# A change to a kernel

A Trainium2 kernel in raw Bass. Each change is traced through the code before it is run; then its result is given, and at the end why.

## The inputs

From the reference program:

~~~python
D_MODEL = 1024
BATCH = 1
SEQ = 256
DEPTH = 2
GRID_W = 64
ROPE_THETA = 10000.0
NORM_EPS = 1e-6
Q_BLOCK = 128
GDN_HEADS = 4
GDN_DK = 128
GDN_DV = 128
GDN_CONV = 5
GDN_CHUNK = 64
DIFF_HEADS = 4
DIFF_DQK = 64
DIFF_DV = 2 * DIFF_DQK
GQA_HEADS = 8
GQA_KV = 2
GQA_DH = 64
N_BRANCH = 3
GDN_W = GDN_HEADS * GDN_DV
DIFF_W = DIFF_HEADS * DIFF_DV
GQA_W = GQA_HEADS * GQA_DH
GDN_QKV = GDN_HEADS * (2 * GDN_DK + GDN_DV)
IN_SIZES = (
    GDN_QKV,
    GDN_W,
    2 * GDN_HEADS,
    2 * GDN_HEADS,
    DIFF_HEADS * 2 * DIFF_DQK,
    DIFF_HEADS * 2 * DIFF_DQK,
    DIFF_W,
    GQA_HEADS * GQA_DH,
    GQA_KV * GQA_DH,
    GQA_KV * GQA_DH,
    N_BRANCH * D_MODEL,
)
IN_COLS = sum(IN_SIZES)
N_GROUPS = 4
EXPERTS_PER_GROUP = 8
N_EXPERTS = N_GROUPS * EXPERTS_PER_GROUP
TOPK = 2
EXPERT_FF = 512
MOE_BLOCK = 256
kernel_name = 'hybrid_gdn_diff_axialgqa_hiermoe_encoder'
~~~

The reference program's inputs, by name, type and shape:

~~~text
x: float32 [1, 256, 1024]
attn_norm_w: float32 [2, 1024]
w_in: float32 [2, 1024, 7440]
gdn_conv_w: float32 [2, 5, 1536]
gdn_a_log: float32 [2, 2, 4]
gdn_dt_bias: float32 [2, 2, 4]
gdn_norm_w: float32 [2, 128]
diff_lambda: float32 [2, 4, 64]
diff_norm_w: float32 [2, 128]
gqa_q_norm_w: float32 [2, 64]
gqa_k_norm_w: float32 [2, 64]
w_branch_a: float32 [2, 512, 1024]
w_branch_b: float32 [2, 512, 1024]
w_branch_c: float32 [2, 512, 1024]
w_out: float32 [2, 1024, 1024]
ffn_norm_w: float32 [2, 1024]
router_group_w: float32 [2, 1024, 4]
router_group_b: float32 [2, 4]
router_expert_w: float32 [2, 1024, 32]
router_expert_b: float32 [2, 32]
expert_w_gate: float32 [2, 32, 1024, 512]
expert_w_up: float32 [2, 32, 1024, 512]
expert_w_down: float32 [2, 32, 512, 1024]
final_norm_w: float32 [1024]
~~~

## The kernel

This version passes the check below. Parts that the changes do not touch are left out, as marked.

~~~python
import concourse.bass as bass
from concourse import mybir
from contextlib import ExitStack
import math
F32 = mybir.dt.float32
F32R = mybir.dt.float32r
BF16 = mybir.dt.bfloat16
I32 = mybir.dt.int32
ALU = mybir.AluOpType
ACT = mybir.ActivationFunctionType
AX = mybir.AxisListType
P = 128
D_MODEL = 1024
SEQ = 256
NT = SEQ // P
KC = D_MODEL // P
EPS = 1e-6
HEADS = 4
DH = 128
TAPS = 5
N_EXPERTS = 32
N_GROUPS = 4
PER_GROUP = 8
FF = 512
CAP = 32
ROUTER = 8 + 32
ROUNDS = SEQ // CAP
SETS = 3
JOBS = 48
LEVELS = 5
SCALE = 64 ** -0.5
C_Q, C_Z, C_BA, C_DQ, C_DK, C_DV, C_CQ, C_CKV, C_GATE = 0, 1536, 2048, 2064, 2576, 3088, 3600, 4112, 4368
RING = 6
UNITS = 5
U_CQ, U_CKV, U_DQ, U_DK, U_DV, U_GQ, U_GK, U_GV, U_Z = range(9)
ORDER = (2, 1, 0)
U_GATE0, U_BRANCH, U_GATE1 = (9, 12, 15), (11, 14, 17), (10, 13, 16)
U_OUT = 18
N_FIXED = 20
K_IDENT, K_ONES, K_UF, K_UB, K_SF, K_SB = (128 * n for n in range(6))
K_FIRST = 768
K_LEVEL = K_FIRST + 2 * 32
K_SAME = K_LEVEL + 2 * (LEVELS - 1) * 64
K_UNIT = K_SAME + HEADS
K_COSD = K_UNIT + 32
K_SIND, K_COSG, K_SING = K_COSD + 128, K_COSD + 256, K_COSD + 384
K_IOTA = K_COSD + 512
K_LAM = K_IOTA + SEQ
K_THR = K_LAM + 4
K_HALF = K_THR + 8
K_INDEX = K_HALF + 16
K_ALL = K_INDEX + 1
# ... lines 53 to 79 left out
    def rope(pos, dim):
        inv = np.float32(1.0) / np.power(np.float32(10000.0), np.arange(0, dim, 2, dtype=np.float32) / np.float32(dim))
        ang = pos.astype(np.float32)[:, None] * inv[None, :].astype(np.float32)
        cos, sin = np.cos(ang), np.sin(ang)
        return np.concatenate([cos, cos], 1), np.concatenate([-sin, sin], 1)
# ... lines 85 to 100 left out
def encoder_trunk(nc, x, attn_norm_w, w_in, gdn_conv_w, gdn_a_log, gdn_dt_bias, gdn_norm_w, diff_lambda, diff_norm_w,
# ... lines 102 to 107 left out
    def sb(name, cols, dt=F32):
        start_of[name] = (nc.sbuf_base + 31) // 32 * 32
        return top.enter_context(nc.sbuf_tensor(name, [P, cols], dt))
    def rounded(name, tensor, at, *dims):
        t = nc.alloc_sbuf_tensor_at(name, [P, math.prod(dims)], F32R, offset=start_of[tensor] + 4 * at)
        return view(t, 0, *dims)
# ... lines 114 to 124 left out
    ps = [top.enter_context(nc.psum_tensor(f"ps{i}", [P, 512], F32)) for i in range(8)]
    def view(t, at, *dims):
        n = math.prod(dims)
        v = t[:, at:at + n]
        if len(dims) == 1:
            return v
        names = "abcd"[:len(dims)]
        return v.rearrange(f"p ({' '.join(names)}) -> p {' '.join(names)}", **dict(zip(names, dims)))
    ident = cst[:, K_IDENT:K_IDENT + P]
    ones = cst[:, K_ONES:K_ONES + P]
    cum = [cst[:, K_UF:K_UF + P], cst[:, K_UB:K_UB + P]]
    strict = [cst[:, K_SF:K_SF + P], cst[:, K_SB:K_SB + P]]
    def level(direction, n):
        at = K_LEVEL + (direction * (LEVELS - 1) + n - 1) * 64
        return cst[:, at:at + 64].rearrange("p (a n) -> p a n", a=HEADS)
# ... lines 140 to 142 left out
    X = view(x_sb, 0, NT, D_MODEL)
    HT = view(hT, 0, KC, SEQ)
    XN = view(xn, 0, NT, D_MODEL)
    p_at = [0]
    def param(*dims):
        v = view(par, p_at[0], *dims)
        p_at[0] += math.prod(dims)
        return v
# ... lines 151 to 164 left out
    def tiny(*dims):
        v = view(small, s_at[0], *dims)
        s_at[0] += math.prod(dims)
        return v
# ... lines 169 to 188 left out
    idx = top.enter_context(nc.sbuf_tensor("idx", [P, NT * 8], mybir.dt.uint32))
    idx3 = idx[:, :].rearrange("p (t k) -> p t k", t=NT)
    exact = top.enter_context(nc.sbuf_tensor("exact", [P, 3 * P], BF16))
# ... lines 192 to 203 left out
    jobtab = top.enter_context(nc.sbuf_tensor("jobtab", [P, 2 * JOBS], I32))[:, :].rearrange("p (a j) -> p a j", a=2)
# ... lines 205 to 220 left out
    QT, KT = view(arena, 8960, HEADS, SEQ), view(arena, 9984, HEADS, SEQ)
    yb, yc = view(xn, 0, NT, 512), view(xn, 1024, NT, 512)
    LT = view(arena, 0, 4, HEADS, P)
    INT = view(arena, 2048, 4, HEADS, P)
    DI = view(arena, 4096, 4, HEADS, P)
    DT = view(arena, 6144, 4, HEADS, P)
    E = view(arena, 11040, 4, HEADS, P)
    LTm, DIm, DTm = view(arena, 0, 16, P), view(arena, 4096, 16, P), view(arena, 6144, 16, P)
    XBD = view(arena, 6144, 16, 64)
    LTA, LTO = view(arena, 7168, 16, 32), view(arena, 7680, 16, 32)
    XTB = view(arena, 8192, 4, 4, 32)
    XA, XTA = view(arena, 11040, 16, 32), view(arena, 11552, 16, 32)
    YBD = view(arena, 12064, 4, 256)
    YM = view(arena, 11040, 8, 64)
# ... lines 235 to 239 left out
    SPARE = (RING - 1) * 4096
# ... lines 241 to 265 left out
    def slot(u):
        return ring[:, (u % UNITS) * 4096:(u % UNITS + 1) * 4096]
    def expert_slot(n):
        return ring[:, n * 4096:(n + 1) * 4096] if n < RING else view(arena, 3872 + (n - RING) * 4096, 4096)
    def unit8(u):
        return slot(u).rearrange("p (c n) -> p c n", c=8)
    def bcast(ap, shape):
        return ap.broadcast_to(shape)
    names = {}
    def sem(name):
        if name not in names:
            names[name] = top.enter_context(nc.semaphore(name))
        return names[name]
    def sem_again(name, old):
        names[name] = sem(old)
        return names[name]
# ... lines 282 to 289 left out
    def cleared(pool, *stages):
        for name in names:
            if name.startswith(stages):
                pool.sem_clear(names[name])
    p_columns, p_early, p_late = sem("column_params_landed"), sem("early_params_landed"), sem("late_params_landed")
    def units_of(n):
        return len(range(n, N_FIXED, UNITS))
    def unit_landed(eng, l, u):
        eng.wait_ge(landed[u % UNITS], 16 * (l * units_of(u % UNITS) + u // UNITS + 1))
# ... lines 299 to 320 left out
    def last_unit(n):
        return max(u for u in range(N_FIXED) if u % UNITS == n)
    def load_early(sp, l):
        one = slice(l, l + 1)
        for dst, src in (
            (convrows[0:60], gdn_conv_w[one].rearrange("o k (c p) -> (o k c) p", p=P)),
            (convrows[60:68], attn_norm_w[one].rearrange("o (c p) -> (o c) p", p=P)),
            (convrows[68:76], ffn_norm_w[one].rearrange("o (c p) -> (o c) p", p=P)),
        ):
            sp.dma_start(dst, src).then_inc(p_columns, 16)
    def load_more(sp, l):
        one = slice(l, l + 1)
        for dst, src in (
            (qn_w, gqa_q_norm_w[one].broadcast_to([P, 64])),
            (kn_w, gqa_k_norm_w[one].broadcast_to([P, 64])),
            (wba, w_in[one, :, C_BA:C_BA + 16].rearrange("o (c p) n -> p (o c) n", c=KC)),
        ):
            sp.dma_start(dst, src).then_inc(p_early, 16)
# ... lines 339 to 353 left out
    def load_expert(sp, l, e, n):
        if n % 3 < 2:
            w = (expert_w_gate, expert_w_up)[n % 3].rearrange("l e (p c) f -> (l e) p c f", c=KC)
            dst = (tenth[:, :] if n == 3 * SETS else expert_slot(n)).rearrange("p (o c f) -> p o c f", o=1, c=KC)
        else:
            w = expert_w_down.rearrange("l e (p c) d -> (l e) p c d", c=4)
            dst = expert_slot(n).rearrange("p (o c d) -> p o c d", o=1, c=4)
        src = w[bass.ds(l * N_EXPERTS + e, 1)].rearrange("o p c f -> p o c f")
        sp.dma_start(dst, src).then_inc(m_land[n], 16)
    def chain(eng, s):
        count = [0]
        def link(ins):
            count[0] += 1
            ins.then_inc(s, 1)
            eng.wait_ge(s, count[0])
        return link
    def root_asker(v, asked, given):
        count = [0]
        def ask(ins):
            count[0] += 1
            ins.then_inc(asked, 1)
        def got():
            v.wait_ge(given, count[0])
        return ask, got
    def roots(pool, asked, given, args):
        for n, a in enumerate(args):
            pool.wait_ge(asked, n + 1)
            half = cst[:, K_HALF:K_HALF + math.prod(a.shape[1:])]
            if len(a.shape) == 3:
                half = half.rearrange("p (t h) -> p t h", t=a.shape[1])
            pool.tensor_tensor(a, a, half, ALU.pow).then_inc(given, 1)
    z_sq, z_asked, z_root, z_w, z_out, z_y = (sem("z_" + n) for n in ("squares", "root_asked", "root", "gain", "stored", "y"))
    s_x, s_ident, s_cst = (top.enter_context(nc.semaphore(n)) for n in ("x_landed", "identity_landed", "constants_landed"))
    m_x = sem("m_x_written")
    a_squares, a_asked, a_root, a_spread, a_turned, a_convt, a_gain, a_ht = (
        sem("a_" + n) for n in ("squares", "root_asked", "root", "root_spread", "turned", "columns_turned", "gain", "hT"))
    a_banks, spread = ps[4:8], ps[3][:, 0:SEQ]
    b_hh, b_hl, b_hlp, b_hi, b_lo, b_used = (sem("b_" + n) for n in ("hT_high", "hT_low", "hT_low_pool", "w_high", "w_low", "w_used"))
    b_free, b_rope, b_turned, b_out = sem("b_free"), sem("b_rope"), sem("b_turned"), sem("b_out")
    b_chain, b_sq, b_ba, b_asked, b_root = sem("b_chain"), sem("b_squares"), sem("b_ba"), sem("b_root_asked"), sem("b_root")
    streamed_b = (U_CQ, U_CKV, U_DQ, U_DK, U_DV)
    items = [(u, t) for u in streamed_b for t in range(NT)]
    roped = 8
    chunks_b = [(u, j, 256 if u == U_CKV else 512) for u in streamed_b for j in range(KC)]
    used_at.update({u: (b_used, KC * (n + 1)) for n, u in enumerate(streamed_b)})
    def product_done(i):
        return b_used, KC * (i // NT + 1)
    def x_ready(eng, l):
        if l == 0:
            eng.wait_ge(s_x, 16)
        else:
            eng.wait_ge(m_x, 4)
    def project_sync(sp, l):
        if l == 0:
            sp.dma_start(cst[:, 0:P], consts[:, 0:P]).then_inc(s_ident, 16)
            sp.dma_start(cst[:, K_HALF:K_ALL], consts[:, K_HALF:K_ALL]).then_inc(s_ident, 16)
            sp.dma_start(X, x.rearrange("b (t p) d -> p (b t) d", p=P)).then_inc(s_x, 16)
            load_early(sp, l)
            load_unit(sp, l, 0)
            sp.dma_start(cst[:, P:K_HALF], consts[:, P:K_HALF]).then_inc(s_cst, 16)
            load_more(sp, l)
            for u in range(1, UNITS):
                load_unit(sp, l, u)
            load_late(sp, l)
        for u in range(UNITS, UNITS + 5):
            load_unit(sp, l, u)
        sp.wait_ge(s_cst, 16)
        sp.wait_ge(p_late, 16 * 10 * (l + 1))
    def project_tensor(pe, l):
        pe.wait_ge(s_ident, 32)
        x_ready(pe, l)
        for c in range(KC):
            for t in range(NT):
                ins = pe.transpose(a_banks[c // 2][:, (c % 2) * SEQ + t * P:(c % 2) * SEQ + (t + 1) * P],
                                   X[:, t, c * P:(c + 1) * P], ident)
            if c % 2:
                ins.then_inc(a_turned, 1)
            if c == 3:
                pe.wait_ge(p_columns, 16 * 3 * (l + 1))
                pe.transpose(ps[2][:, 0:76], convrows[0:76], ident[0:76, 0:76]).then_inc(a_convt, 1)
        pe.wait_ge(a_root, 1)
        for t in range(NT):
            ins = pe.matmul(spread[:, t * P:(t + 1) * P], bcast(rstd[:, t:t + 1], [P, P]), ident, start=True, stop=True)
        ins.then_inc(a_spread, 1)
        def heads(i):
            pe.wait_ge(b_rope, i + 1)
            if i >= 2:
                pe.wait_ge(b_out, i - 1)
            for j in range(2 if items[i][0] == U_CKV else HEADS):
                ins = pe.transpose(ps[4 + i % 2][:, j * P:(j + 1) * P], rope_b[:, i % 2, j * P:(j + 1) * P], ident)
            ins.then_inc(b_turned, 1)
        for q, (u, c, cols) in enumerate(chunks_b):
            n = q // KC
            if c == 0 and n >= 2:
                pe.wait_ge(b_free, 2 * n - 2)
            if q < KC:
                pe.wait_ge(*((b_hl, c // 2 + 1) if c < 4 else (b_hlp, c // 2 - 1)))
            pe.wait_ge(b_lo, q + 1)
            w, w_low = b_w_hi[:, q % 4, 0:cols], w_lo[u % UNITS][:, c * 512:c * 512 + cols]
            for t in range(NT):
                bank, tok = ps[(2 * n + t) % 4][:, 0:cols], slice(t * P, (t + 1) * P)
                pe.matmul(bank, HT_hi[:, c, tok], w, start=(c == 0), stop=False)
                pe.matmul(bank, HT_hi[:, c, tok], w_low, start=False, stop=False)
                ins = pe.matmul(bank, b_HT_lo[:, c, tok], w, start=False, stop=(c == KC - 1))
            ins.then_inc(b_used, 1)
            if q == KC - 1:
                pe.wait_ge(p_early, 16 * 3 * (l + 1))
                for t in range(NT):
                    for cc in range(KC):
                        ins = pe.matmul(ps[6][:, t * 16:(t + 1) * 16], HT[:, cc, t * P:(t + 1) * P], wba[:, cc],
                                        start=(cc == 0), stop=(cc == KC - 1))
                ins.then_inc(b_ba, 1)
            if c == KC - 1 and n >= 1:
                for t in range(NT):
                    heads(2 * (n - 1) + t)
    def project_scalar(act, l):
        def squares_of(i):
            act.wait_ge(*product_done(i))
            if i >= 2:
                act.wait_ge(b_rope, i - 1)
            n = 512 if items[i][0] == U_CQ else 128
            act.activation(squares[:, i % 2, 0:n], ps[i % 4][:, 0:n], ACT.Square).then_inc(b_sq, 1)
        def heads_out(i):
            u, t = items[i]
            dst = {U_DQ: dqT, U_DK: dkT, U_CQ: cqT, U_CKV: ckT}[u]
            nh = 2 if u == U_CKV else HEADS
            act.wait_ge(b_turned, i + 1)
            act.activation(dst[:, :, t * P:(t + 1) * P],
                           ps[4 + i % 2][:, 0:nh * P].rearrange("p (j q) -> p j q", j=nh), ACT.Copy).then_inc(b_out, 1)
        def high(j):
            act.wait_ge(a_ht, j + 1)
            act.activation(HT_hi[:, 2 * j:2 * j + 2], HT[:, 2 * j:2 * j + 2], ACT.Copy).then_inc(b_hh, 1)
        def w_high(q):
            u, c, cols = chunks_b[q]
            if c == 0:
                unit_landed(act, l, u)
            if q >= 4:
                act.wait_ge(b_used, q - 3)
            act.activation(b_w_hi[:, q % 4, 0:cols], unit8(u)[:, c, 0:cols], ACT.Copy).then_inc(b_hi, 1)
        x_ready(act, l)
        act.activation(junk[:, 0], X[:, 0], ACT.Square, accum_out=ss[:, 0:1]).then_inc(a_squares, 1)
        if l:
            w_high(0)
            w_high(1)
            high(0)
            high(1)
        else:
            high(0)
            w_high(0)
            high(1)
            w_high(1)
        w_high(2)
        high(2)
        w_high(3)
        high(3)
        for q, (u, c, cols) in enumerate(chunks_b):
            n = q // KC
            if q >= 4:
                w_high(q)
            if c == 3:
                for t in range(NT):
# ... lines 515 to 582 left out
        def scaled(j):
            v.wait_ge(a_turned, j + 1)
            for c in (2 * j, 2 * j + 1):
                ins = v.scalar_tensor_tensor(HT[:, c], a_banks[j][:, (c % 2) * SEQ:(c % 2 + 1) * SEQ], g_attn[:, c:c + 1], spread_sb,
                                             ALU.mult, ALU.mult)
            ins.then_inc(a_ht, 1)
        def low(j):
            v.wait_ge(b_hh, j + 1)
            v.tensor_tensor(b_HT_lo[:, 2 * j:2 * j + 2], HT[:, 2 * j:2 * j + 2], HT_hi[:, 2 * j:2 * j + 2].bitcast(F32),
                            ALU.subtract).then_inc(b_hl, 1)
        def w_low(q):
            u, c, cols = chunks_b[q]
            v.wait_ge(b_hi, q + 1)
            v.tensor_tensor(w_lo[u % UNITS][:, c * 512:c * 512 + cols], unit8(u)[:, c, 0:cols], b_w_hi[:, q % 4, 0:cols].bitcast(F32),
                            ALU.subtract).then_inc(b_lo, 1)
# ... lines 598 to 645 left out
        def _(sp):
            project_sync(sp, 0)
        @block.tensor
        def _(pe):
            project_tensor(pe, 0)
        @block.scalar
        def _(act):
            project_scalar(act, 0)
        @block.vector
        def _(v):
            project_vector(v, 0)
        @block.gpsimd
        def _(pool):
            project_pool(pool, 0)
    for l in range(depth):
# ... lines 661 to 666 left out
        STEPS = 8
# ... lines 668 to 672 left out
        def filled(kind, g):
            return fills_at[kind, g, 1] + 1
# ... lines 675 to 682 left out
        EARLY = 16
        used_at.update({u: (f_used, q + 1) for u, q in ended.items()})
        def chunk(u, j, low=False):
            at = (j % 4) * 1024 + j // 4 * 512 if u in U_BRANCH else j * 512
            return (w_lo[u % UNITS] if low else slot(u))[:, at:at + 512]
        def high_of(q):
            if q >= EARLY:
                return w_hi[:, q % 4]
            return early_w_hi[:, q % 4] if q < 8 else early_w_hi[:, 2 + q % 2]
        tok = (qtok, ktok, vtok)
        used_at.update({U_GQ + g: (d_fill, filled("proj", g)) for g in range(3)})
        with nc.Block() as block:
            @block.sync
            def _(sp):
                for u in range(UNITS + 5, UNITS + 8):
                    load_unit(sp, l, u)
            @block.tensor
            def _(pe):
                def scores(s):
                    if s >= 2:
                        pe.wait_ge(c_exp, s - 1)
                    for t in range(NT):
                        for m in range(2):
                            half = slice(64 * m, 64 * m + 64)
                            q, k = (dqT[half, s], dkT[half, s]) if s < 4 else (cqT[half, s - 4], ckT[half, (s - 4) // 2])
                            ins = pe.matmul(ps[2 * (s % 2) + m][:, t * SEQ:(t + 1) * SEQ], q[:, t * P:(t + 1) * P], k,
                                            start=True, stop=True)
                    ins.then_inc(c_score, 1)
                def turn(s, m, f):
                    pe.wait_ge(c_prob, s + 1)
                    if f:
                        pe.wait_ge(c_pT, f)
                    for t in range(NT):
                        for kt in range(NT):
                            ins = pe.transpose(ps[4][:, kt * SEQ + t * P:kt * SEQ + (t + 1) * P],
                                               probs[:, s % 2, m, t, kt * P:(kt + 1) * P], ident)
                    ins.then_inc(c_turned, 1)
                def weighted(s, m, f):
# ... lines 721 to 732 left out
                def fill(kind, g, w):
# ... lines 734 to 745 left out
                    elif kind == "tok":
                        pe.wait_ge(d_silu, g + 1)
                        for h in range(HEADS):
                            ins = pe.transpose(bank[:, h * DH:(h + 1) * DH], conv[:, g % 2, h, w * P:(w + 1) * P], ident)
                    else:
                        pe.wait_ge(d_norm, g + 1)
                        for h in range(HEADS):
                            ins = pe.transpose(bank[:, h * P:(h + 1) * P], tok[g][:, w, h], ident)
                    ins.then_inc(d_fill, 1)
                scores(0)
# ... lines 756 to 778 left out
                def exps(s):
                    act.wait_ge(c_max, s + 1)
                    if s >= 2:
                        act.wait_ge(c_turned, first_fill[s - 1])
                    for m in range(2):
                        for t in range(NT):
                            ins = act.activation(probs[:, s % 2, m, t], ps[2 * (s % 2) + m][:, t * SEQ:(t + 1) * SEQ], ACT.Exp,
                                                 bias=nmx[:, s % 2, 2 * m + t:2 * m + t + 1], scale=SCALE,
                                                 accum_out=rsum[:, s % 2, 2 * m + t:2 * m + t + 1])
                    ins.then_inc(c_exp, 1)
# ... lines 789 to 803 left out
                def silu(g):
                    act.wait_ge(d_conv, 2 * g + 2)
                    act.activation(conv[:, g % 2], conv[:, g % 2], ACT.Silu).then_inc(d_silu, 1)
                def square(g):
                    act.wait_ge(d_empty, filled("tok", g))
                    act.activation(conv_flat[:, g % 2], tok[g].rearrange("p t h d -> p (t h d)"),
                                   ACT.Square).then_inc(d_sq, 1)
# ... lines 811 to 842 left out
                def maxima(s):
                    v.wait_ge(c_score, s + 1)
                    for m in range(2):
                        ins = v.tensor_reduce(mx[:, s % 2, 2 * m:2 * m + 2],
                                              ps[2 * (s % 2) + m][:, :].rearrange("p (t k) -> p t k", t=NT), AX.X, ALU.max)
                    link(ins)
                    v.tensor_scalar(nmx[:, s % 2], mx[:, s % 2], -SCALE, None, ALU.mult).then_inc(c_max, 1)
# ... lines 850 to 877 left out
                def l2norm(g):
                    v.wait_ge(d_sq, g + 1)
                    link(v.tensor_reduce(qss, conv_flat[:, g % 2].rearrange("p (t h d) -> p t h d", t=NT, h=HEADS), AX.X, ALU.add))
                    ask(v.tensor_scalar(qrs, qss, EPS, None, ALU.add))
                    got()
                    if g == 0:
                        link(v.tensor_scalar(qrs, qrs, DH ** -0.5, None, ALU.mult))
                    v.tensor_tensor(tok[g], tok[g], bcast(qrs.unsqueeze(3), [P, NT, HEADS, DH]), ALU.mult).then_inc(d_norm, 1)
# ... lines 886 to 925 left out
            def _(pool):
                cleared(pool, "h_", "f_", "m_", "expert_landed")
                roots(pool, d_asked, d_root, [qrs, qrs])
                pool.wait_ge(d_fill, filled("proj", 2))
                for j in range(4):
                    pool.tensor_tensor(HT_lo[:, 2 * j:2 * j + 2], HT[:, 2 * j:2 * j + 2], HT_hi[:, 2 * j:2 * j + 2].bitcast(F32),
                                       ALU.subtract).then_inc(f_hl, 1)
# ... lines 933 to 947 left out
        def heads3(bank):
            return bank[:, :].rearrange("p (h i) -> p h i", h=HEADS)
        def per_head(cols):
            return bcast(cols.unsqueeze(2), [P, HEADS, P])
        def columns(m, direction, n):
            return m.rearrange("p m (b a s) -> p m b a s", a=2, s=1 << n)[:, :, :, direction]
        def quarter(n):
            return slice(32 * n, 32 * n + 32)
        def half_of(d):
            return slice(8 * d, 8 * d + 8)
        def first_second(d, p):
            return 2 * p + d, 2 * p + 1 - d
        def all_heads(m):
            return bcast(m.unsqueeze(1), [P, HEADS, P])
        with nc.Block() as block:
            @block.tensor
            def _(pe):
# ... lines 965 to 1002 left out
                def turned(n, d):
                    pe.wait_ge(e_xa, 2 * (n - 1) + d + 1)
                    if n > 1:
                        pe.wait_ge(e_xt, 2 * (n - 2) + d + 1)
                    for G in (2 * d, 2 * d + 1):
                        for h in range(HEADS):
                            ins = pe.matmul(t_at[d][quarter(h), (G % 2) * P:(G % 2 + 1) * P], XA[:, 4 * G + h], ident, start=True, stop=True)
                    ins.then_inc(e_t, 1)
                def y_of(n, d):
                    pe.wait_ge(e_xb, 2 * (n - 1) + d + 1)
                    if n < LEVELS:
                        pe.wait_ge(e_xb_dve, 2 * (n - 1) + d + 1)
                    for G in (2 * d, 2 * d + 1):
                        for h in range(HEADS):
                            ins = pe.matmul(y_at[d][quarter(h), (G % 2) * 64:(G % 2 + 1) * 64], (LTA if n < LEVELS else LTO)[:, 4 * G + h],
                                            XBD[:, 4 * G + h], start=True, stop=True)
                    ins.then_inc(e_y, 1)
                def z_of(n, d):
                    pe.wait_ge(e_ym, 2 * (n - 1) + d + 1)
                    pe.wait_ge(e_xt, 2 * (n - 1) + d + 1)
                    for G in (2 * d, 2 * d + 1):
                        for b in range(4):
                            ins = pe.matmul(z_at[d][quarter(b), (G % 2) * 64:(G % 2 + 1) * 64], XTB[:, G, b], YBD[:, G, b * 64:(b + 1) * 64],
                                            start=True, stop=True)
                    ins.then_inc(e_z, 1)
# ... lines 1028 to 1061 left out
                for G in range(4):
                    for h in range(HEADS):
                        ins = pe.transpose(tbank[G][:, h * P:(h + 1) * P], DI[:, G, h], ident)
                    ins.then_inc(e_t6, 1)
                dense(9)
# ... lines 1067 to 1116 left out
                def early_high(q):
                    u, j = chunks[q]
                    if j == 0:
                        unit_landed(act, l, u)
                    if q >= 8:
                        act.wait_ge(f_used, q - 1)
                    elif q >= 4:
                        act.wait_ge(f_used, q - 3)
                    act.activation(high_of(q), chunk(u, j), ACT.Copy).then_inc(f_hi, 1)
# ... lines 1126 to 1137 left out
                def spread(n, d):
                    act.wait_ge(e_xa, 2 * (n - 1) + d + 1)
                    for b in range(2):
                        ins = act.activation(XBD[quarter(b), half_of(d), 16 * b:16 * b + 16].rearrange("p m (b s) -> p m b s", s=1 << n),
                                             columns(XA[quarter(b), half_of(d)], d, n), ACT.Copy)
                    ins.then_inc(e_xb, 1)
                def turned_out(n, d):
                    act.wait_ge(e_t, 2 * (n - 1) + d + 1)
                    act.activation(XTB[:, 2 * d:2 * d + 2], t_at[d][:, 0:2 * P].rearrange("p (g b i) -> p g b i", g=2, b=4), ACT.Copy).then_inc(e_xt, 1)
# ... lines 1147 to 1191 left out
                def early_low(q):
                    u, j = chunks[q]
                    pool.wait_ge(f_hi, q + 1)
                    pool.tensor_tensor(chunk(u, j, low=True), chunk(u, j), high_of(q).bitcast(F32), ALU.subtract).then_inc(f_lo, 1)
# ... lines 1196 to 1223 left out
            def _(v):
# ... lines 1225 to 1246 left out
                def spread(n, d):
                    v.wait_ge(e_xa, 2 * (n - 1) + d + 1)
                    for b in (2, 3):
                        ins = v.tensor_copy(XBD[quarter(b), half_of(d), 16 * b:16 * b + 16].rearrange("p m (b s) -> p m b s", s=1 << n),
                                            columns(XA[quarter(b), half_of(d)], d, n))
                    ins.then_inc(e_xb_dve, 1)
# ... lines 1253 to 1264 left out
                for n in range(1, LEVELS + 1):
# ... lines 1266 to 1282 left out
                    if n < LEVELS:
# ... lines 1284 to 1290 left out
                        G = n - 1
# ... lines 1292 to 1314 left out
                for d in range(2):
                    t = 1 - d
                    G = 2 * d + t
# ... lines 1318 to 1330 left out
        with nc.Block() as block:
            @block.sync
            def _(sp):
                for u in range(UNITS + 8, N_FIXED):
                    load_unit(sp, l, u)
                for n in range(3):
                    sp.wait_ge(*used_at[last_unit(n)])
                    load_expert(sp, l, 0, n)
                load_expert(sp, l, 1, RING - 1)
            @block.tensor
            def _(pe):
                def turn(src, banks):
                    for h in range(HEADS):
                        for t in range(NT):
                            ins = pe.transpose(banks[h // 2][:, (h % 2) * SEQ + t * P:(h % 2) * SEQ + (t + 1) * P],
                                               src[:, t, h * P:(h + 1) * P], ident)
                    ins.then_inc(f_t, 1)
                def product(u):
# ... lines 1349 to 1390 left out
                def high(y):
                    n = ORDER.index(y)
                    act.wait_ge(f_t, n + 1)
                    for j in range(2):
                        ins = act.activation(yT_hi[y][:, 2 * j:2 * j + 2].rearrange("p h t -> p (h t)"), yT_banks[y][j][:, :],
                                             ACT.Copy, scale=gains[y])
                    ins.then_inc(f_yh, 1)
                def gates(k, n):
                    act.wait_ge(f_used, ended[(U_GATE0, U_GATE1)[n][k]] + 1)
                    for t in range(NT):
                        i = 4 * k + 2 * n + t
                        if i >= 4:
                            act.wait_ge(f_m, i - 3)
                        act.activation(sig[:, i % 4], ps[4 + 2 * n + t][:, :], ACT.Sigmoid).then_inc(f_sig, 1)
                def silu_z():
                    act.activation(zs, zs, ACT.Silu).then_inc(f_zs, 1)
                def squares():
                    act.activation(ysq_a, oa.rearrange("p t h e -> p (t h e)"), ACT.Square).then_inc(f_sq, 1)
# ... lines 1409 to 1429 left out
                def low(y):
                    n = ORDER.index(y)
                    v.wait_ge(f_yh, n + 1)
                    for j in range(2):
                        part = slice(2 * j, 2 * j + 2)
                        ins = v.scalar_tensor_tensor(yT_lo[y][:, part].rearrange("p h t -> p (h t)"), yT_banks[y][j][:, :], gains[y],
                                                     yT_hi[y][:, part].rearrange("p h t -> p (h t)"), ALU.mult, ALU.subtract)
                    ins.then_inc(f_yl, 1)
                def root_b():
                    v.wait_ge(f_sq_b, 1)
                    link(v.tensor_reduce(yss[:, 0:8], ysq.rearrange("p (g e) -> p g e", e=DH), AX.X, ALU.add))
                    v.tensor_tensor(ndl, n_diff, cst[:, K_LAM + 2 * l + 1:K_LAM + 2 * l + 2], ALU.mult)
                    ask(v.tensor_scalar(yrs[:, 0:8], yss[:, 0:8], 1.0 / DH, EPS, ALU.mult, ALU.add))
                def norm_b():
                    got()
                    v.tensor_tensor(yb.rearrange("p t (h e) -> p (t h) e", h=HEADS), yb.rearrange("p t (h e) -> p (t h) e", h=HEADS),
                                    bcast(yrs[:, 0:8].unsqueeze(2), [P, 8, DH]), ALU.mult).then_inc(f_yn, 1)
                def root_a():
                    v.wait_ge(f_sq, 1)
                    link(v.tensor_reduce(yss[:, 8:16], ysq_a.rearrange("p (g e) -> p g e", e=DH), AX.X, ALU.add))
                    ask(v.tensor_scalar(yrs[:, 8:16], yss[:, 8:16], 1.0 / DH, EPS, ALU.mult, ALU.add))
                def norm_a():
                    got()
                    v.tensor_tensor(oa.rearrange("p t h e -> p (t h) e"), oa.rearrange("p t h e -> p (t h) e"),
                                    bcast(yrs[:, 8:16].unsqueeze(2), [P, 8, DH]), ALU.mult).then_inc(f_on, 1)
                def gated_a():
                    v.wait_ge(f_zs, 1)
                    v.wait_ge(f_on, 1)
                    v.tensor_tensor(oa.rearrange("p t h e -> p (t h e)"), oa.rearrange("p t h e -> p (t h e)"),
                                    zs.rearrange("p t n -> p (t n)"), ALU.mult).then_inc(f_ya, 1)
                def merge(k, n):
                    v.wait_ge(f_used, ended[U_BRANCH[k]] + 1 - (4 if n == 0 else 0))
                    for t in range(NT):
                        i = 4 * k + 2 * n + t
                        v.wait_ge(f_sig, i + 1)
                        dst = merged[:, t, n * 512:(n + 1) * 512]
                        if k == 0:
                            v.tensor_tensor(dst, ps[2 * n + t][:, :], sig[:, i % 4], ALU.mult).then_inc(f_m, 1)
                        else:
                            link(v.tensor_tensor(sig[:, i % 4], ps[2 * n + t][:, :], sig[:, i % 4], ALU.mult))
                            v.tensor_tensor(dst, dst, sig[:, i % 4], ALU.add).then_inc(f_m, 1)
# ... lines 1471 to 1485 left out
            def _(pool):
                pool.tensor_tensor(ysq, yb.rearrange("p t n -> p (t n)"), yb.rearrange("p t n -> p (t n)"), ALU.mult).then_inc(f_sq_b, 1)
                roots(pool, f_asked, f_root, [yrs[:, 0:8], yrs[:, 8:16]])
                cleared(pool, "c_", "d_", "g_", "e_")
        h_t, h_mh, h_ml, h_hi, h_lo, h_used, h_x, h_sq, h_xt, h_xt_act, h_xt_dve, h_xn, h_chain = (
            sem_again("h_" + n, "e_" + old) for n, old in (
                ("turned", "gc"), ("merged_high", "gc_copied"), ("merged_low", "gc_rows"), ("w_high", "kk"), ("w_low", "diff"), ("w_used", "exp"),
                ("residual", "masked"), ("squares", "lt"), ("x_turned", "y"), ("xT_act", "ym"), ("xT_dve", "z"), ("xn", "updated"), ("chain", "chain")))
        h_asked, h_root, h_gain = (sem_again("h_" + n, "e_" + old) for n, old in (("root_asked", "u"), ("root", "v"), ("router_gain", "kd")))
        used_at.update({U_OUT + n: (h_used, KC * (n + 1)) for n in range(2)})
# ... lines 1496 to 1500 left out
        def x_half(n):
            return X[:, :, n * 512:(n + 1) * 512]
        bank_a, bank_b, bank_c, bank_d = ps[4:8]
        wd = [expert_slot(3 * k + 2).rearrange("p (c n) -> p c n", c=4) for k in range(SETS)]
        h_kept = sem_again("h_residual_kept", "e_x_spread")
        def gate_up(k):
            pair = ring[:, 3 * k * 4096:(3 * k + 2) * 4096] if k < 2 else view(arena, 3872, 8192)
            return pair.rearrange("p (u c g f) -> p u c g f", u=2, c=KC, g=4)
        def jobs(eng, body, apart=0):
            J = eng.alloc_register(f"jobs{l}")
            eng.reg_mov(J, 1)
            def of_expert(i, k):
                n = eng.value_load(nbi[0:1, bass.ds(i * SETS + k, 1)], min_val=1, max_val=ROUNDS)
                with eng.Fori(0, n) as r:
                    body(eng.snap(J), i, k, r)
                    eng.reg_add(J, J, 1)
# ... lines 1517 to 1525 left out
        with nc.Block() as block:
            @block.sync
            def _(sp):
# ... lines 1529 to 1535 left out
                sp.wait_ge(h_xn, NT)
                sp.wait_ge(h_kept, 1)
                load_expert(sp, l, SETS, 3 * SETS)
                sp.wait_ge(h_nb, 1)
                ended = sp.alloc_register(f"jobs_ended{l}")
                sp.reg_mov(ended, 0)
                def count(i, k):
                    n = sp.value_load(nbi[0:1, bass.ds(i * SETS + k, 1)], min_val=1, max_val=ROUNDS)
                    sp.reg_add(ended, ended, n)
                def refill(i, k, load, gate=True):
                    count(i, k)
                    if gate:
                        sp.wait_ge(m_gate, sp.snap(ended))
                        load(i, 3 * k)
                    sp.wait_ge(m_gu, sp.snap(ended))
                    load(i, 3 * k + 1)
                    sp.wait_ge(m_down, sp.snap(ended))
                    load(i, 3 * k + 2)
                def next_expert(i, n):
                    load_expert(sp, l, (i + 1) * SETS + n // 3, n)
                def next_unit(i, n):
                    if n < UNITS:
                        load_unit(sp, l + 1, n)
                def next_but_one(i, n):
                    load_expert(sp, l, (i + 2) * SETS if n == 0 else (i + 1) * SETS + n // 3, n)
# ... lines 1561 to 1565 left out
                    load_late(sp, l + 1)
                else:
                    sp.dma_start(fw, final_norm_w.rearrange("(o d) -> o d", o=1).broadcast_to([P, D_MODEL])).then_inc(z_w, 16)
                for k in range(SETS):
                    refill(1, k, next_expert, gate=k > 0)
                with sp.Fori(2, N_EXPERTS // SETS - 1) as i:
                    for k in range(SETS):
                        refill(i, k, next_expert)
                for k in range(N_EXPERTS % SETS):
                    refill(N_EXPERTS // SETS - 1, k, next_expert)
                if l + 1 < depth:
                    count(N_EXPERTS // SETS - 1, 2)
                    for k in range(N_EXPERTS % SETS):
                        refill(N_EXPERTS // SETS, k, next_unit)
                sp.free_register(ended)
                if l + 1 < depth:
                    project_sync(sp, l + 1)
                else:
                    for t in range(NT):
                        sp.wait_ge(z_y, t + 1)
                        sp.dma_start(out[0, t * P:(t + 1) * P, :], fin[:, t]).then_inc(z_out, 16)
                    sp.wait_ge(z_out, 16 * NT)
            @block.tensor
            def _(pe):
                def turn_x(n):
                    for t in range(NT):
                        pe.wait_ge(h_x, 2 * n + t + 1)
                        for c in range(4):
                            ins = pe.transpose(ps[2 * n + c // 2][:, (c % 2) * SEQ + t * P:(c % 2) * SEQ + (t + 1) * P],
                                               X[:, t, n * 512 + c * P:n * 512 + (c + 1) * P], ident)
                            if t == NT - 1 and c % 2:
                                ins.then_inc(h_xt, 1)
                def router(n):
                    pe.wait_ge(h_xt_act, n + 1)
                    pe.wait_ge(h_xt_dve, n + 1)
                    for c in range(4 * n, 4 * n + 4):
                        part = slice(64 * (c % 2), 64 * (c % 2) + 64)
                        ins = pe.matmul(ps[4][part, 0:SEQ], rw[:, c], XT[:, c], start=(c < 2), stop=(c >= KC - 2))
                    return ins
                for c in range(KC):
                    for t in range(NT):
                        ins = pe.transpose(ps[c // 2][:, (c % 2) * SEQ + t * P:(c % 2) * SEQ + (t + 1) * P],
                                           merged[:, t, c * P:(c + 1) * P], ident)
                    if c % 2:
                        ins.then_inc(h_t, 1)
                for q, (u, c) in enumerate(chunks):
                    pe.wait_ge(h_ml, c // 2 + 1)
                    pe.wait_ge(h_lo, q + 1)
                    w, w_low = o_w_hi[:, q % 3], w_lo[u % UNITS][:, c * 512:(c + 1) * 512]
                    for t in range(NT):
                        bank, tok = ps[4 + 2 * (u - U_OUT) + t][:, :], slice(t * P, (t + 1) * P)
                        pe.matmul(bank, mergedT_hi[:, c, tok], w, start=(c == 0), stop=False)
                        pe.matmul(bank, mergedT_hi[:, c, tok], w_low, start=False, stop=False)
                        ins = pe.matmul(bank, mergedT_lo[:, c, tok], w, start=False, stop=(c == KC - 1))
                    ins.then_inc(h_used, 1)
                    if q == KC + 2:
                        turn_x(0)
                    if q == KC + 4:
                        pe.wait_ge(h_gain, 2)
                        router(0)
                turn_x(1)
                router(1).then_inc(h_r, 1)
                pe.wait_ge(h_rt, 1)
                for t in range(NT):
                    ins = pe.matmul(ps[5][:, 128 + t * ROUTER:128 + (t + 1) * ROUTER], routed[:, t * P:(t + 1) * P], pair_sum, start=True, stop=True)
                ins.then_inc(h_rs, 1)
                def residual(q):
                    return pe.matmul(ps[q][:, :].rearrange("p (t n) -> p t n", t=NT), ident, X[:, :, q * 256:(q + 1) * 256], start=True, stop=True)
                for q in range(3):
                    residual(q)
                pe.wait_ge(h_a, 1)
                pe.matmul(ps[5][:, 0:32], strict_bf, assigned_bf[:, 0], start=True, stop=True)
                pe.matmul(ps[5][:, 32:64], strict_bf, assigned_bf[:, 1], start=True, stop=False)
                pe.matmul(ps[5][:, 32:64], ones_bf, assigned_bf[:, 0], start=False, stop=True)
                pe.matmul(ps[5][:, 64:96], ones_bf, assigned_bf[:, 0], start=True, stop=False)
                pe.matmul(ps[5][:, 64:96], ones_bf, assigned_bf[:, 1], start=False, stop=True).then_inc(h_pos, 1)
                residual(3).then_inc(h_kept, 1)
                def gather(J):
                    pe.wait_ge(m_sel, J)
                    for t in range(NT):
                        for g in range(4):
                            ins = pe.matmul(bank_a[32 * g:32 * g + 32, 0:256], sel[:, t], XN[:, t, g * 256:(g + 1) * 256],
                                            start=(t == 0), stop=(t == NT - 1))
                    ins.then_inc(m_gathered, 1)
                def turn(J):
                    pe.wait_ge(m_rows, J)
                    for h in range(2):
                        ins = pe.transpose(bank_a[:, 256 + h * P:256 + (h + 1) * P], rows[:, h * P:(h + 1) * P], ident)
                    ins.then_inc(m_turned, 1)
                def scatter():
                    for t in range(NT):
                        for q in range(4):
                            part = slice(32 * q, 32 * q + 32)
                            ins = pe.matmul(ps[q][:, t * 256:(t + 1) * 256], selwT[part, t], ymoe[part],
                                            start=False, stop=True, skip_group_check=True)
                    return ins
                def job(J, i, k, r):
                    pe.wait_ge(m_xg, J)
                    landing = i * 16 + 16 if isinstance(i, int) else pe.snap(i * 16 + 16)
                    w = gate_up(k)
                    spare = tenth[:, :].rearrange("p (c g f) -> p c g f", c=KC, g=4)
                    for u in range(2):
                        from_tenth = k == 0 and u == 0 and isinstance(i, int) and i == 1
                        if from_tenth:
                            pe.wait_ge(m_land[3 * SETS], 16)
                        elif k == 0 and u == 0:
                            pe.wait_ge(m_land[0], max(i * 16, 16) if isinstance(i, int) else pe.snap(i * 16))
                        else:
                            pe.wait_ge(m_land[3 * k + u], landing)
                        for c in range(KC):
                            for g in range(4):
                                ins = pe.matmul(bank_b[32 * g:32 * g + 32, u * P:(u + 1) * P], xg[:, c], spare[:, c, g] if from_tenth else w[:, u, c, g],
                                                start=(c == 0), stop=(c == KC - 1))
                        ins.then_inc((m_gate, m_gu)[u], 1)
                        if u == (1 if isinstance(i, int) and i == 0 and k == 0 else 0):
                            pe.wait_ge(m_selwT, J)
                            pe.wait_ge(m_y, J)
                            scatter()
                            gather(pe.snap(J + 1))
                    pe.wait_ge(m_hid, J)
                    for c in range(4):
                        for g in range(4):
                            part = slice(32 * g, 32 * g + 32)
                            ins = pe.matmul(bank_c[part, c * CAP:(c + 1) * CAP], hid[:, c * 32:(c + 1) * 32], ident[:, part], start=True, stop=True)
                    ins.then_inc(m_hid_turned, 1)
                    turn(pe.snap(J + 1))
                    pe.wait_ge(m_hidT, J)
                    pe.wait_ge(m_land[3 * k + 2], landing)
                    for c in range(4):
                        for q in range(4):
                            ins = pe.matmul(bank_d[32 * q:32 * q + 32, 0:256], hidT[:, c], wd[k][:, c, q * 256:(q + 1) * 256],
                                            start=(c == 0), stop=(c == 3))
                    ins.then_inc(m_down, 1)
                    for t in range(NT):
                        ins = pe.transpose(bank_c[:, 256 + t * P:256 + (t + 1) * P], selw[:, t].rearrange("p g s -> p (g s)"), ident)
                    ins.then_inc(m_tw, 1)
                pe.wait_ge(h_xn, NT)
                gather(1)
                turn(1)
                pe.wait_ge(m_jobs, 1)
                for n in range(2):
                    ins = pe.transpose(bank_c[0:1, 256 + n * P:256 + (n + 1) * P], jf[:, n:n + 1], ident)
                ins.then_inc(m_jobs_turned, 1)
                jobs(pe, job, apart=2)
                pe.wait_ge(m_end, 1)
                scatter().then_inc(m_scattered, 1)
                if l + 1 < depth:
                    project_tensor(pe, l + 1)
            @block.scalar
            def _(act):
                def xT_out(n):
                    act.wait_ge(h_xt, 2 * n + 2)
                    act.activation(XT[:, 4 * n + 2:4 * n + 4].rearrange("p c t -> p (c t)"), ps[2 * n + 1][:, :], ACT.Copy).then_inc(h_xt_act, 1)
                for q, (u, c) in enumerate(chunks):
                    if q < 4:
                        act.wait_ge(h_t, q + 1)
                        act.activation(mergedT_hi[:, 2 * q:2 * q + 2].rearrange("p c t -> p (c t)"), ps[q][:, :], ACT.Copy).then_inc(h_mh, 1)
                    if c == 0:
                        unit_landed(act, l, u)
                    if q >= 3:
                        act.wait_ge(h_used, q - 2)
                    act.activation(o_w_hi[:, q % 3], unit8(u)[:, c], ACT.Copy).then_inc(h_hi, 1)
                    if q == KC + 5:
                        xT_out(0)
                act.wait_ge(h_x, 3)
                act.activation(junk[:, 0], X[:, 0], ACT.Square, accum_out=ss[:, 0:1]).then_inc(h_sq, 1)
                xT_out(1)
                act.wait_ge(h_r, 1)
                act.activation(routed, ps[4][:, 0:SEQ], ACT.Copy).then_inc(h_rt, 1)
                act.wait_ge(h_root, 1)
                act.wait_ge(h_x, 4)
                for t in range(NT):
                    act.activation(XN[:, t].rearrange("p (c f) -> p c f", c=KC), X[:, t].rearrange("p (f c) -> p c f", c=KC), ACT.Copy,
                                   scale=rstd[:, t:t + 1]).then_inc(h_xn, 1)
                act.wait_ge(h_gm, 1)
                for t in range(NT):
                    ins = act.activation(gexp[:, t], logit[:, t, 0:4], ACT.Exp, bias=ngm[:, t:t + 1], accum_out=gsum[:, t:t + 1])
                ins.then_inc(h_ge, 1)
                act.wait_ge(h_e1, 1)
                act.activation(e1, e1, ACT.Exp).then_inc(h_ev, 1)
                def job(J, i, k, r):
                    act.wait_ge(m_gu, J)
                    act.activation(sg, bank_b[:, 0:P], ACT.Silu).then_inc(m_sg, 1)
                    act.wait_ge(m_hid_turned, J)
                    act.activation(hidT.rearrange("p c s -> p (c s)"), bank_c[:, 0:P], ACT.Copy).then_inc(m_hidT, 1)
                    act.wait_ge(m_down, J)
                    act.activation(ymoe, bank_d[:, 0:256], ACT.Copy).then_inc(m_y, 1)
                act.wait_ge(h_nb, 1)
                jobs(act, job)
                act.wait_ge(m_scattered, 1)
                for q in (0, 2):
                    act.activation(X[:, :, q * 256:(q + 1) * 256], ps[q][:, :].rearrange("p (t n) -> p t n", t=NT), ACT.Copy).then_inc(m_x, 1)
                if l + 1 < depth:
                    project_scalar(act, l + 1)
                else:
                    act.wait_ge(m_x, 4)
                    act.activation(fin[:, 0], X[:, 0], ACT.Square, accum_out=ss[:, 0:1]).then_inc(z_sq, 1)
            @block.vector
            def _(v):
                link = chain(v, h_chain)
                def xT_out(n):
                    v.wait_ge(h_xt, 2 * n + 1)
                    v.tensor_copy(XT[:, 4 * n:4 * n + 2].rearrange("p c t -> p (c t)"), ps[2 * n][:, :]).then_inc(h_xt_dve, 1)
                def residual(n):
                    v.wait_ge(h_used, KC * (n + 1))
                    for t in range(NT):
                        dst = X[:, t, n * 512:(n + 1) * 512]
                        v.tensor_tensor(dst, dst, ps[4 + 2 * n + t][:, :], ALU.add).then_inc(h_x, 1)
                for q, (u, c) in enumerate(chunks):
                    if q < 4:
                        v.wait_ge(h_mh, q + 1)
                        v.tensor_tensor(mergedT_lo[:, 2 * q:2 * q + 2].rearrange("p c t -> p (c t)"), ps[q][:, :],
                                        mergedT_hi[:, 2 * q:2 * q + 2].rearrange("p c t -> p (c t)").bitcast(F32), ALU.subtract).then_inc(h_ml, 1)
                    v.wait_ge(h_hi, q + 1)
                    v.tensor_tensor(w_lo[u % UNITS][:, c * 512:(c + 1) * 512], unit8(u)[:, c], o_w_hi[:, q % 3].bitcast(F32),
                                    ALU.subtract).then_inc(h_lo, 1)
                    if q == KC + 1:
                        residual(0)
                    if q == KC + 5:
                        xT_out(0)
                residual(1)
                xT_out(1)
                v.wait_ge(h_x, 4)
# ... lines 1789 to 1820 left out
                def select(e, r):
                    for t in range(NT):
                        ins = v.tensor_scalar(sel[:, t], cst[:, bass.ds(r * CAP + K_IOTA, CAP)], posn[:, t, bass.ds(e, 1)], None, ALU.is_equal)
                    ins.then_inc(m_sel, 1)
                def rows_out(J):
                    v.wait_ge(m_gathered, J)
                    v.tensor_copy(rows, bank_a[:, 0:256]).then_inc(m_rows, 1)
                def gained(J):
                    v.wait_ge(m_turned, J)
                    v.tensor_tensor(xg.rearrange("p (g h) s -> p h g s", h=2), bank_a[:, 256:512].rearrange("p (h g s) -> p h g s", h=2, g=4),
                                    bcast(g_ffn.rearrange("p (g h) -> p h g", h=2).unsqueeze(3), [P, 2, 4, CAP]),
                                    ALU.mult).then_inc(m_xg, 1)
# ... lines 1833 to 1900 left out
            def _(pool):
                pool.tensor_tensor(rw, rw, bcast(g_router.unsqueeze(2), [P, KC, 64]), ALU.mult).then_inc(h_gain, 1)
                pool.tensor_tensor(pair_sum, ident[:, 0:ROUTER], ident[:, 64:64 + ROUTER], ALU.add).then_inc(h_gain, 1)
                roots(pool, h_asked, h_root, [rstd])
                pool.memset(ymoe, 0.0).then_inc(m_y, 1)
                pool.memset(selwT, 0.0).then_inc(m_selwT, 1)
                if l + 1 < depth:
                    project_pool(pool, l + 1)
                else:
                    roots(pool, z_asked, z_root, [rstd])
    top.close()
_INS = ['x', 'attn_norm_w', 'w_in', 'gdn_conv_w', 'gdn_a_log', 'gdn_dt_bias', 'gdn_norm_w', 'diff_lambda', 'diff_norm_w',
# ... lines 1913 to 1915 left out
_OUTS = [((1, SEQ, D_MODEL), 'float32')]
def kernel(**inputs):
# ... lines 1918 to 1923 left out
    for name in _INS:
        a = _np.ascontiguousarray(inputs[name])
        arrays[f"in_{name}_dram"] = a
        args.append(nc.dram_tensor(f"in_{name}_dram", a.shape, _mybir.dt.from_np(a.dtype), kind="ExternalInput").ap())
    c = shape_constants()
    arrays["consts_dram"] = c
    args.append(nc.dram_tensor("consts_dram", c.shape, _mybir.dt.from_np(c.dtype), kind="ExternalInput").ap())
    for i, (shape, dtype) in enumerate(_OUTS):
        dt = _mybir.dt.from_np(_np.dtype(dtype))
        args.append(nc.dram_tensor(f"out_{i}_dram", shape, dt, kind="ExternalOutput").ap())
# ... lines 1934 to 1938 left out
~~~

## The check

Each version is built for the chip and then run in the instruction-level simulator with its race detector on. The run must end, and the outputs must be finite and agree with the reference within bounds. A version can fail by a data race, a semaphore race, a deadlock, NaN or inf, wrong values, a read of memory that it has not written, or a refusal by the build. The simulator fills memory that was never written with NaN and refuses most reads of bytes that still belong to an earlier tile.

## Change 1, to the kernel above

~~~diff
--- before.py
+++ after.py
@@ -435,6 +435,8 @@
         for t in range(NT):
             ins = pe.matmul(spread[:, t * P:(t + 1) * P], bcast(rstd[:, t:t + 1], [P, P]), ident, start=True, stop=True)
         ins.then_inc(a_spread, 1)
+        for n in range(2):
+            pe.matmul(ps[0][:, :], ident, X[:, 0, 0:512], start=True, stop=True)
         def heads(i):
             pe.wait_ge(b_rope, i + 1)
             if i >= 2:
@@ -1639,7 +1641,6 @@
                 pe.matmul(ps[5][:, 32:64], ones_bf, assigned_bf[:, 0], start=False, stop=True)
                 pe.matmul(ps[5][:, 64:96], ones_bf, assigned_bf[:, 0], start=True, stop=False)
                 pe.matmul(ps[5][:, 64:96], ones_bf, assigned_bf[:, 1], start=False, stop=True).then_inc(h_pos, 1)
-                residual(3).then_inc(h_kept, 1)
                 def gather(J):
                     pe.wait_ge(m_sel, J)
                     for t in range(NT):
@@ -1701,7 +1702,9 @@
                     ins.then_inc(m_tw, 1)
                 pe.wait_ge(h_xn, NT)
                 gather(1)
+                residual(3).then_inc(h_kept, 1)
                 turn(1)
+                pe.matmul(ps[4][:, 0:SEQ], ident, XN[:, 0, 0:SEQ], start=True, stop=True)
                 pe.wait_ge(m_jobs, 1)
                 for n in range(2):
                     ins = pe.transpose(bank_c[0:1, 256 + n * P:256 + (n + 1) * P], jf[:, n:n + 1], ident)
~~~

### Trace

1. The diff by hunks.
   - Hunk 1, `project_tensor`: two matmuls write `ps[0][:, :]` from `ident` and `X[:, 0, 0:512]`, after the `a_spread` increment. They have no semaphore.
   - Hunk 2: `residual(3).then_inc(h_kept, 1)` leaves its place behind the `h_pos` matmuls.
   - Hunk 3: the same line reappears between `gather(1)` and `turn(1)`. A matmul from `ident` and `XN[:, 0, 0:SEQ]` into `ps[4][:, 0:256]` follows `turn(1)`, with no wait and no increment.

2. Hunk 1, operands. 512 fp32 columns are one 2 KiB bank, and the moving limit is 512. `ident` is covered by `pe.wait_ge(s_ident, 32)`. X is covered by `x_ready`: `s_x` 16 in layer 0, `m_x` 4 in layer 1. Both operands are in SBUF and the output in PSUM, which is legal.

3. Hunk 1, bank 0. Can a reader of `ps[0]` still be active? In layer 0 this block earlier uses `ps[2]`, `ps[3]` and `ps[4:8]`, not `ps[0]`. In layer 1 the scalar engine copies `ps[0]` and `ps[2]` to X with one `m_x` increment each. A total of 4 needs the other two copies as well, so all reads are over. Then chunk q=0 (n=0, t=0) writes `ps[(0+0)%4]` = `ps[0]` with `start=(c == 0)`, which discards the added product. The Trainium skill states that matmuls start and complete in program order, so these writes land before chunk 0. Readers come after `b_used`. Harmless.

4. Hunks 2 and 3, bank 3. Who used `ps[3]` before? `turn_x(1)` writes `ps[2]` and `ps[3]`; the scalar engine copies `ps[3]` and increments `h_xt_act`. `router(1)` waits `h_xt_act` 2, so that read is over. The next user is `scatter`, with q=3 and `start=False`, inside job 1, which is later on the tensor queue than the moved line. Its base is therefore still written first, and its bits are set.

5. The moved increment: can it close a cycle? `sp.wait_ge(h_kept, 1)` holds the load into `tenth`, and then the sync queue's `h_nb` wait. The tensor engine now reaches `residual(3)` only after `gather(1)` has met `m_sel` 1. The printed `select` needs `posn` and increments `m_sel`; the positions come after `h_pos`, which is still incremented earlier. Nothing printed makes `m_sel` depend on `h_kept` or on the tenth slot. Some vector lines between are left out. The consumer of `tenth` waits `m_land[9]` 16 in the i=1 job, much later. No cycle is shown.

6. X under the moved read. The printed guard for overwriting is `h_kept` itself, still attached to `residual(3)`, together with `h_xn` for the XN copies. The later X writes wait `m_scattered`. The read keeps its protection.

7. Last matmul, columns 0:256 of `ps[4]` (`bank_a`). `gather(1)` filled them; `rows_out(1)` copies them and increments `m_rows`; `turn(1)` begins with `pe.wait_ge(m_rows, J)`, J=1. The bytes overwritten were already read. XN was written before `pe.wait_ge(h_xn, NT)`, so it is initialised.

8. Last matmul, the rest of the same bank. `turn(1)` transposes into `bank_a[:, 256:384]` and `[:, 384:512]` and then sets `m_turned` to 1. `gained(1)` does `v.wait_ge(m_turned, J)` and reads `bank_a[:, 256:512]` on the vector engine, incrementing `m_xg`. Does anything hold the new matmul until that read ends? The tensor queue goes from the transpose with `m_turned` straight into the matmul on `ps[4]`. The `m_xg` wait occurs only at the start of `job`, and `m_jobs` is waited after the new line. So the write to columns 0:256 and the read of columns 256:512 are released by the same event and nothing orders them.

9. Are disjoint columns enough? The Trainium skill's PSUM page says a tensor-engine write and a vector access to one bank and quadrant collide even at disjoint columns, and that guarding must be by bank. The matmul covers all 128 partitions, and so does the read; all four quadrants are shared. It runs in both layers. The printed loop avoids this elsewhere: `gather(J + 1)` comes after `m_xg` J, which closes the read of the bank before the next write.

10. Could the vector read be delayed past the matmul? Even then no semaphore says so, and the `m_turned` release places both right next to each other. A detector of bank conflicts has the pair to report. Hunk 1 and the moved residual show no fault; the forecast is a PSUM bank conflict on `ps[4]` between the added matmul and `gained(1)`.

Verdict before the run: it fails with a data race (chance of passing: 8 in 100).

### Result

The version failed with a data race.

~~~text
PsumBankConflict: PSUM bank conflict (core 0): DVE READ(ps4) and the earlier PE WRITE(ps4) both use PSUM bank 4, partitions 0-31, and nothing orders them: the earlier instruction is PE instruction #1602 and engine DVE is only synchronized with PE instructions through #1601.
Prior Instruction I-4221 :  PE Matmult out=[dt.float32@ps4_set:[[512, 128], [1, 256]]] in=[dt.float32@xn_set:[[2048, 128], [1, 256]], dt.float32@cst_set:[[2177, 128], [1, 128]]] start_tensor_calc=True stop_tensor_calc=True tile_size=(128, 128) tile_position=(0, 0) 
Current Instruction I-6708 : DVE TensorTensor wait:S[m_rows_turned]>=1 out=[dt.float32@arena_set+576:[[16160, 128], [32, 2], [64, 4], [1, 32]]] in=[dt.float32@ps4_set+256:[[512, 128], [1, 256]], dt.float32@par_set:[[1320, 128], [1, 2], [2, 4], [0, 32]]] op=AluOpType.mult  update:S[m_xg]++1
~~~

## Trying a fix

Step 8 found this fault: PE #1602 is the added `ps[4]` matmul, #1601 ends `turn(1)`, and I-6708 is `gained(1)`, released by `m_rows_turned` at 1. The matmul needs that read's own completion, `m_xg` 1, which step 9 names for `gather(J + 1)`.

~~~diff
--- before.py
+++ after.py
@@ -1705,4 +1705,5 @@
                 residual(3).then_inc(h_kept, 1)
                 turn(1)
+                pe.wait_ge(m_xg, 1)
                 pe.matmul(ps[4][:, 0:SEQ], ident, XN[:, 0, 0:SEQ], start=True, stop=True)
                 pe.wait_ge(m_jobs, 1)
~~~

The wait orders the matmul after the bank 4 read; `gather(2)` follows in queue order. The new risk is a cycle if `gained(1)` needed `m_jobs_turned`, set later on PE. The message shows DVE synchronized only through #1601 there, so it does not. The increment of `m_xg` to 2 depends on PE work after this wait. A hidden fault in layer 1 or left-out lines remains a small risk. Chance of passing: 92 in 100.

The patched version passed the check.

The run confirms that a wait for `m_xg` 1 ends the conflict without a deadlock; the patched version was not run on a chip. It cures the fault and keeps every line of the change. The `m_jobs` wait and the two `jf` transposes now also come behind `gained(1)`; whether they could run before it without the patch rests on left-out lines. Putting the wait and the matmul after `m_jobs_turned` would not add that order, but it was not run. No run tested a hunk alone.

## Why change 1 failed

The deciding rule is from the Trainium skill's PSUM page: two engines must be ordered per bank and quadrant, not per address. Before the change, no matmul stood between `turn(1)` and the `m_jobs` wait, and the next write to `bank_a` came behind `pe.wait_ge(m_xg, J)` in `job`.

On a chip, the skill page says overlapping accesses raise `PSUM_COLLISION` and mostly corrupt the read; whether these two overlap in time is not run.

The trace in hindsight. The trace forecast the failure rightly and for the true cause; steps 8 and 9 decide the case. One wording at the end of step 8, which step 10 leans on, is wrong: only the read is released by `m_turned`, while the added matmul waits for no semaphore and just follows the transposes in the tensor queue. That nothing orders the two holds. The patched version keeps both matmuls of hunk 1 and the moved `residual(3)`, so the doubts weighed in steps 3 to 6 close for the simulator, for all the hunks together. Step 5 rested partly on left-out vector lines, as it said.

To carry over. When a matmul is added, look for every read or write by another engine in the PSUM bank and quadrants that it writes, at any column, and for the wait that orders the two.
